# A change to a kernel

A Trainium2 kernel in Tile. Each change is traced through the code before it is run; then its result is given, and at the end why.

## The inputs

From the reference program:

~~~python
D_MODEL = 1024
BATCH = 1
SEQ = 1024
DEPTH = 1
GRID_W = 64
CTX_LEN = 256
N_MIXERS = 3
N_MOD = 6
NORM_EPS = 1e-6
FFN_HIDDEN = ((8 * D_MODEL + 3 * 256 - 1) // (3 * 256)) * 256
S5_GROUP_CH = 16
S5_GROUPS = D_MODEL // S5_GROUP_CH
S5_STATE = 64
SSD_D_INNER = 2 * D_MODEL
SSD_HEADDIM = 64
SSD_HEADS = SSD_D_INNER // SSD_HEADDIM
SSD_GROUPS = 8
SSD_HPG = SSD_HEADS // SSD_GROUPS
SSD_STATE = 128
SSD_CONV = 5
SSD_CHUNK = 128
SSD_BC_DIM = 2 * 2 * SSD_GROUPS * SSD_STATE
SSD_CONV_DIM = SSD_D_INNER + SSD_BC_DIM
SSD_IN_DIM = SSD_D_INNER + SSD_CONV_DIM + 2 * SSD_HEADS
NA_HEADS = 16
NA_HEAD_DIM = D_MODEL // NA_HEADS
NA_ROWS = 8
NA_COLS = 16
N_S5 = (DEPTH + N_MIXERS - 1) // N_MIXERS
N_SSD = (DEPTH + N_MIXERS - 2) // N_MIXERS
N_NA = (DEPTH + N_MIXERS - 3) // N_MIXERS
kernel_name = "hybrid_s5_ssd_natten_prefix_dit"
F32 = jnp.float32
~~~

The reference program's inputs, by name, type and shape:

~~~text
x: float32 [1, 1024, 1024]
c: float32 [1, 1024]
ctx: float32 [1, 256, 1024]
c_ctx: float32 [1024]
ada_w: float32 [1, 1024, 6144]
ada_b: float32 [1, 6144]
norm_mix: float32 [1, 1024]
norm_ffn: float32 [1, 1024]
norm_final: float32 [1024]
ffn_w1: float32 [1, 1024, 2816]
ffn_w3: float32 [1, 1024, 2816]
ffn_w2: float32 [1, 2816, 1024]
s5_lam_re: float32 [1, 2, 64, 64]
s5_lam_im: float32 [1, 2, 64, 64]
s5_log_step: float32 [1, 2, 64]
s5_b_re: float32 [1, 2, 64, 64, 16]
s5_b_im: float32 [1, 2, 64, 64, 16]
s5_c_re: float32 [1, 2, 64, 16, 64]
s5_c_im: float32 [1, 2, 64, 16, 64]
s5_d: float32 [1, 1024]
s5_w_glu: float32 [1, 1024, 1024]
s5_b_glu: float32 [1, 1024]
ssd_w_in: float32 [0, 1024, 8256]
ssd_conv_w: float32 [0, 5, 6144]
ssd_conv_b: float32 [0, 6144]
ssd_dt_bias: float32 [0, 2, 32]
ssd_a_log: float32 [0, 2, 32]
ssd_d: float32 [0, 32]
ssd_norm: float32 [0, 2048]
ssd_w_out: float32 [0, 2048, 1024]
na_w_qkv: float32 [0, 1024, 3072]
na_w_o: float32 [0, 1024, 1024]
na_rpb: float32 [0, 16, 15, 31]
~~~

## The kernel

This version passes the check below. Parts that the changes do not touch are left out, as marked.

~~~python
import math
from contextlib import ExitStack
import numpy as np
import concourse.bass as bass
import concourse.tile as tile
from concourse import mybir
F32 = mybir.dt.float32
R32 = mybir.dt.float32r
I32 = mybir.dt.int32
AF = mybir.ActivationFunctionType
OP = mybir.AluOpType
AX = mybir.AxisListType
P = 128
D = 1024
# ... lines 15 to 18 left out
T = 8
G = 64
HC = 16
# ... lines 22 to 30 left out
def s5_ffn_kernel(tc, a, out):
    nc = tc.nc
    V, S, E, PE, SY = nc.vector, nc.scalar, nc.gpsimd, nc.tensor, nc.sync
    ctx = ExitStack()
    with ctx:
        ctx.enter_context(tc.manual_schedule())
        sb = ctx.enter_context(tc.tile_pool(name="sb", bufs=1))
        def region(tag, kb, dt=F32):
            return sb.tile([P, int(kb * 256)], dt, tag=tag, name=tag)
        def view(reg, kb, shape, parts=P):
            off = int(round(kb * 256))
            n = int(np.prod(shape))
            v = reg[:parts, off:off + n]
            if len(shape) > 1:
                names = "abcdef"[:len(shape)]
                v = v.rearrange(f"p ({' '.join(names)}) -> p {' '.join(names)}",
                                **{k: d for k, d in zip(names, shape)})
            return v
        R0 = region("r0", 7)
        RA = region("ra", 80.5)
        RU1, RU2 = region("ru1", 25), region("ru2", 15)
        C01, C23 = region("c01", 32), region("c23", 32)
        RXa, RXc = region("rxa", 8), region("rxc", 8)
        def bc(ap, axis, n):
            sh = list(ap.shape)
            sh.insert(axis, n)
            return ap.unsqueeze(axis).to_broadcast(sh)
        def tt(o, x, y, op, eng=V):
            eng.tensor_tensor(out=o, in0=x, in1=y, op=op)
        def stt(o, x, s, y, op0, op1, eng=V):
            eng.scalar_tensor_tensor(out=o, in0=x, scalar=s, in1=y, op0=op0, op1=op1)
        def ts(o, x, s1, op0, s2=None, op1=None, eng=V):
            if op1 is None:
                eng.tensor_scalar(out=o, in0=x, scalar1=s1, scalar2=None, op0=op0)
            else:
                eng.tensor_scalar(out=o, in0=x, scalar1=s1, scalar2=s2, op0=op0, op1=op1)
        MUL, ADD, SUB = OP.mult, OP.add, OP.subtract
        pos = [0.0]
        def small(shape, parts=P):
            v = view(R0, pos[0], shape, parts)
# ... lines 71 to 83 stand in the diff
        PSTR = RA.ap[0][0]
        def slots(s0, s1, swap=False):
            return bass.AP(tensor=RA.tensor, offset=RA.offset + s0 * P + (G if swap else 0),
                           ap=[[PSTR, P], [-G if swap else G, 2], [(s1 - s0) * P + 32, 2], [1, 32]])
        UB = [view(RU1 if b < 5 else RU2, 5 * b if b < 5 else 5 * (b - 5), [8, 160]) for b in range(8)]
        def Ug(g):
            return UB[g // 8][:, g % 8]
        YA, YB = view(RU1, 0, [3, T, 256]), view(RU2, 0, [T, 256])
        def Yq(q):
            return YA[:, q] if q < 3 else YB
        CL = [view(C01, 0, [2, 16, 8, HC]), view(C01, 16, [2, 16, 8, HC]),
              view(C23, 0, [2, 16, 8, HC]), view(C23, 16, [2, 16, 8, HC])]
        psA = tc.tile_pool(name="psA", bufs=1, space=bass.MemoryType.PSUM, reuse_waits="tile")
        pA = psA.__enter__()
        def pw(shape=(4, P)):
# ... lines 99 to 128 stand in the diff
        ts(k1, lst, LOG2E, MUL, MAGIC, ADD)
        tt(k2, lre, lre, MUL)
        ts(k1, k1, MAGIC, SUB, -127.0, OP.max)
        tt(k3, lim, lim, MUL)
        ts(k1, k1, 127.0, OP.min)
        tt(k2, k2, k3, ADD)
        stt(r1, k1, -LN2H, lst, MUL, ADD)
# ... lines 136 to 166 left out
        for j in range(5, 0, -1):
            stt(sn, sn, SC[j], u2, ADD, MUL)
            stt(cs, cs, CC[j + 1], u2, ADD, MUL)
        stt(sn, sn, 1.0, r2, ADD, MUL)
        stt(cs, cs, CC[1], u2, ADD, MUL)
# ... lines 172 to 179 stand in the diff
        stt(qi, pp, 1.0, q1, ADD, MUL)
        tt(pr, pr, q2, ADD)
        tt(r1, qi, lim, MUL)
        ts(PW[:, 0, 0], pr, 1.0, ADD)
        tt(r2, pr, lre, MUL)
        tt(sn, qi, lre, MUL)
        tt(cs, pr, lim, MUL)
        tt(r1, r1, r2, ADD)
# ... lines 188 to 190 left out
        def cmul(o, x, y, m, eng, tmp):
            a_, b_ = tmp[:, 0, :m], tmp[:, 1, :m]
            yr, yi = (bc(bc(y[:, i], 1, 2), 1, m) for i in range(2))
            tt(a_, x, yr, MUL, eng)
            tt(b_, x[:, :, ::-1], yi, MUL, eng)
            tt(o[:, :, 0], a_[:, :, 0], b_[:, :, 0], SUB, eng)
            tt(o[:, :, 1], a_[:, :, 1], b_[:, :, 1], ADD, eng)
        cmul(PW[:, 1:2], PW[:, 0:1], PW[:, 0], 1, V, cva)
        cmul(CP[:, 1:2], CP[:, 0:1], PW[:, 0], 1, V, cva)
        cmul(PW[:, 3:4], PW[:, 1:2], PW[:, 1], 1, V, cva)
        cmul(CP[:, 2:4], CP[:, 0:2], PW[:, 1], 2, V, cva)
        cmul(CP[:, 4:8], CP[:, 0:4], PW[:, 3], 4, V, cva)
# ... lines 203 to 209 stand in the diff
            sl = slice(64 * d, 64 * d + 64)
# ... lines 211 to 236 stand in the diff
        def bl_mul(hb):
            b, d = divmod(hb, 2)
# ... lines 239 to 245 stand in the diff
        def bl_tr(hb):
            b, d = divmod(hb, 2)
            t1 = BLt[hb % 2][0]
            for j in range(2):
                pt = pw()
                for i in range(4):
# ... lines 252 to 306 stand in the diff
            tt(uc, ctxT[:, gs], bc(rsc, 1, 8), MUL, E)
            tt(uc, uc, bc(cols[:, 1, 1, gs], 2, 32), MUL, E)
            tt(uc, uc, bc(cols[:, 1, 0, gs], 2, 32), ADD, E)
        def u_lat(b):
            for g4 in (2 * b, 2 * b + 1):
                pt = pw()
                for i in range(4):
                    PE.transpose(pt[:, i], X[:, 4 * g4 + i].rearrange("p s h -> p (s h)"), ident)
# ... lines 315 to 321 left out
        def sums(hb):
            b, d = divmod(hb, 2)
            for j in range(4):
                w = Win[(2 * hb + j // 2) % 8]
                pp_ = pw([512])
                pv = pp_[:, 0:320].rearrange("p (r c) -> p r c", r=2)
                for ri in range(2):
                    for gp in range(2):
                        i = 2 * (j % 2) + gp
# ... lines 331 to 350 stand in the diff
        for hb in range(16):
            sums(hb)
# ... lines 353 to 543 stand in the diff
        def gt(k, half):
            pt = pe8([4, P])
            for i in range(4):
                PE.transpose(pt[:, i], Yq(k // 2)[:, 4 * half + i, (k % 2) * P:(k % 2) * P + P], ident)
            h_, l_ = GH[half]
            S.copy(h_[:, :, k], pt)
# ... lines 550 to 570 stand in the diff
        GH[1] = (view(GR, 0, [4, 8, P]), view(GR, 16, [4, 8, P]))
        WR = [(view(GR, 32 + 16 * i, [8 * 256]), view(GR, 40 + 16 * i, [8 * 256])) for i in range(2)]
        W2R = [(view(GR, 64 + 8 * i, [D]), view(GR, 68 + 8 * i, [D])) for i in range(2)]
        BGh, BGl, ones2 = view(GR, 72, [D], parts=1), view(GR, 76, [D], parts=1), view(GR, 64, [P], parts=1)
        x2 = view(C23, 0, [T, D])
        for h in range(4):
            SY.dma_start(x2[:, 2 * h:2 * h + 2], xr[:, 2 * h:2 * h + 2])
# ... lines 578 to 580 left out
        S.copy(ones2, epsc[0:1, 1:2].to_broadcast([1, P]))
        def split(raw, hl):
            S.copy(hl[0], raw)
            tt(hl[1], raw, hl[0].bitcast(F32), SUB)
        def load_glu(cq):
            SY.dma_start(wraw.rearrange("p (k n) -> p k n", k=8),
                         a["w_glu"][:, cq * 256:(cq + 1) * 256].rearrange("(k p) n -> p k n", p=P))
# ... lines 588 to 594 stand in the diff
        def gh_(s):
            h_, l_ = GH[s // 4]
            return h_[:, s % 4], l_[:, s % 4]
        sg = [view(RU2, 8 + i, [256]) for i in range(2)]
        jk = view(RU2, 10, [256])
        ui = [0]
        def glu_unit(cq, s):
            wH, wL = (w.rearrange("p (k n) -> p k n", k=8) for w in WR[cq % 2])
            cs_ = slice(cq * 256, cq * 256 + 256)
            h_, l_ = gh_(s)
# ... lines 605 to 628 left out
        def h2t(s, pool):
            def xb(k):
                return Yq(k // 2)[:, s, (k % 2) * P:(k % 2) * P + P]
            h_, l_ = gh_(s)
            for kk in range(2):
                pt = pool([4, P])
                for i in range(4):
                    PE.transpose(pt[:, i], xb(4 * kk + i), ident)
                for i in range(4):
                    k = 4 * kk + i
                    if i % 2:
                        ts(xb(k), pt[:, i], mod2[:, 1, k:k + 1], MUL, mod2[:, 0, k:k + 1], ADD)
                    else:
                        S.activation(xb(k), pt[:, i], AF.Identity, bias=mod2[:, 0, k:k + 1], scale=mod2[:, 1, k:k + 1])
            hv = YA[:, :, s].rearrange("p q (k n) -> p q k n", k=2)
            h6, l6 = (t[:, 0:6].rearrange("p (q k) n -> p q k n", k=2) for t in (h_, l_))
            S.copy(h6, hv)
            tt(l6, hv, h6.bitcast(F32), SUB)
            hv = YB[:, s].rearrange("p (k n) -> p k n", k=2)
            S.copy(h_[:, 6:8], hv)
            tt(l_[:, 6:8], hv, h_[:, 6:8].bitcast(F32), SUB)
# ... lines 650 to 652 left out
        for cq in range(4):
            if cq < 3:
                load_glu(cq + 1)
            for s in range(T):
# ... lines 657 to 662 left out
                if cq == 3 and s >= 5:
                    h2t(s - 5, pe8)
        rms_half(1)
        h2t(3, pe8)
        psE.__exit__(None, None, None)
        psF = tc.tile_pool(name="psF", bufs=1, space=bass.MemoryType.PSUM, reuse_waits="tile")
        pF = psF.__enter__()
        def pf(shape):
            return pF.tile([P] + list(shape), F32, tag="dn", name="pd", bufs=4)
        NG = 3
        GRi = region("ru1", 25, R32)
        gr = [(view(GRi, 8 * i, [D]), view(GRi, 8 * i + 4, [D])) for i in range(NG)]
        w2raw = view(RU2, 0, [D])
        tmp = [view(RU2, 4 + 2 * i, [512]) for i in range(2)]
        def load2(ft):
            SY.dma_start(w2raw, a["w2"][ft * P:(ft + 1) * P])
            tt(w2raw, w2raw, MB[:, 1], MUL)
            split(w2raw, W2R[ft % 2])
        def up(ft, n):
            wH, wL = (w.rearrange("p (w k n) -> p w k n", w=2, k=8) for w in WR[ft % 2])
            ghh, ghl = gr[ft % NG]
            h_, l_ = GH[n]
            ps_ = []
            for w in range(2):
                pu = pF.tile([P, 512], F32, tag=f"u{w}{n}", name="pu")
                ps_.append(pu)
                for k in range(8):
                    PE.matmul(pu, wH[:, w, k], h_[:, :, k], start=k == 0, stop=False)
                    PE.matmul(pu, wH[:, w, k], l_[:, :, k], start=False, stop=False)
                    PE.matmul(pu, wL[:, w, k], h_[:, :, k], start=False, stop=k == 7)
            t = tmp[n]
            S.activation(t, ps_[0], AF.Silu)
            tt(t, ps_[1], t, MUL)
            ns = slice(512 * n, 512 * n + 512)
            S.copy(ghh[:, ns], t)
            tt(ghl[:, ns], t, ghh[:, ns].bitcast(F32), SUB)
        def down(fts, last):
            for s in range(T):
                for n in range(2):
                    pd = pf([512])
                    ns = slice(512 * n, 512 * n + 512)
                    cs_ = slice(s * P, s * P + P)
                    for i, ft in enumerate(fts):
                        ghh, ghl = gr[ft % NG]
                        wH, wL = W2R[ft % 2]
# ... lines 708 to 714 left out
        NFb = view(RXa, 0, [D])
        SY.dma_start(NFb, a["norm_final"].to_broadcast([P, D]))
        junk2 = view(RXc, 0, [D])
        def fin(s):
            S.activation(junk2, x2[:, s], AF.Square, accum_out=fss[:, s:s + 1])
            S.activation(frs[:, s:s + 1], fss[:, s:s + 1], AF.Sqrt, bias=epsc[:, 0:1], scale=1.0 / D)
            V.reciprocal(frs[:, s:s + 1], frs[:, s:s + 1])
# ... lines 722 to 739 stand in the diff
            if 2 * p + 2 < NFT:
                up(2 * p + 2, 0)
                up(2 * p + 2, 1)
            down([2 * p, 2 * p + 1], p == NFT // 2 - 1)
# ... lines 744 to 748 left out
def layouts(i):
    f = {k: np.asarray(v) for k, v in i.items()}
    c = np.ascontiguousarray
    a = {}
    ident = np.eye(P, dtype=np.float32)
    blk = np.kron(np.eye(8, dtype=np.float32), np.ones((HC, HC), np.float32))
    pat = np.tile(np.eye(HC, dtype=np.float32), (8, 1))
# ... lines 756 to 785 stand in the diff
    a["w13"] = c(w.transpose(3, 2, 0, 1, 4))
    a["w2"] = c(f["ffn_w2"][0])
    a["norm_final"] = c(f["norm_final"].reshape(1, D))
    return a
# ... lines 790 to 802 left out
~~~

## The check

Each version is built for the chip and then run in the instruction-level simulator with its race detector on. The run must end, and the outputs must be finite and agree with the reference within bounds. A version can fail by a data race, a semaphore race, a deadlock, NaN or inf, wrong values, a read of memory that it has not written, or a refusal by the build. The simulator fills memory that was never written with NaN and refuses most reads of bytes that still belong to an earlier tile. Tile gives a tile its slot at its first write; tiles of one tag take their slots in the order in which the code first writes them, while other ready work may be reordered; a deadlock over slots is found when the kernel is built. The race detector takes semaphore waits and drains, with what follows from them, as order. Queue order serves between TensorE's matmuls and transposes, except in the row-tile case below; on another engine it does not order a compute instruction's write after an earlier compute instruction's read, whatever the distance. It also counts as data races, when nothing orders them, two engines on one PSUM bank and 32-partition quadrant, reads included; two matmuls from different row tiles of one tiling mode into one bank and quadrant; and two Pool instructions in which different Q7 cores both read or both write the same 16 partitions, the cores being counted from each operand's start partition. A wait on an engine's compute instruction covers its earlier compute instructions. Most reads of SBUF or PSUM bytes last written under another tensor's name are refused, padding included.

## Change 1, to the kernel above

~~~diff
--- before.py
+++ after.py
@@ -71,13 +71,20 @@
             pos[0] += int(np.prod(shape)) / 256
             assert pos[0] <= 7, pos[0]
             return v
-        ident, blk, pat, sgn = small([P]), small([P]), small([HC]), small([4])
+        cpk = small([2 * P + P + HC + 4 + T + 16 + 16])
+        ident, blk, sel = (cpk[:, i * P:(i + 1) * P] for i in range(3))
+        o_ = 3 * P
+        pat, sgn, msk = cpk[:, o_:o_ + HC], cpk[:, o_ + HC:o_ + HC + 4], cpk[:, o_ + HC + 4:o_ + HC + 12]
+        sc2 = cpk[:, o_ + HC + 12:o_ + HC + 28].rearrange("p (k r) -> p k r", r=2)
+        dcol = cpk[:, o_ + HC + 28:o_ + HC + 44]
+        modb = small([6, T])
+        nrm = small([2, T])
         cols = small([2, 2, G])
-        LL, LI = small([2, 2, G]), small([2, G])
-        st2 = small([2, G])
+        LS = small([2, 3, G])
         KD = small([4, 4, HC])
-        sc2, scs, dcol = small([8, 2]), small([8, 2]), small([16])
-        ss, rstd, rsc, mod2, epsc = small([T]), small([T]), small([32]), small([2, 8]), small([2])
+        scs = small([8, 2])
+        ss, rstd, rsc, mod2, epsc = small([T]), small([T]), small([32]), small([2, T]), small([2])
+        mcol = small([4, T])
         ssq, ss2, rt = small([T, 4]), small([T]), small([T])
         fss, frs = small([T]), small([T])
         ST = view(RA, 0, [161, 2, 2, 32])
@@ -99,30 +106,32 @@
             return pA.tile([P] + list(shape), F32, tag="w", name="pw", bufs=4)
         lamp = view(RU2, 0, [3, P])
         SY.dma_start(lamp, a["lam"])
-        S.dma_start(sc2, a["c2"])
-        cpk = R0[:, 0:P + P + HC + 4]
         S.dma_start(cpk, a["cpk"])
-        S.dma_start(dcol, a["dcol"])
-        GN = view(RXc, 0, [3, HC], parts=64)
-        S.dma_start(GN, a["gn"])
-        BXY = view(C01, 0, [2, P, HC])
-        for d in range(2):
-            SY.dma_start(BXY[:, :, d * 64:(d + 1) * 64], a["bxy"][:, :, d * 64:(d + 1) * 64])
+        S.dma_start(modb, a["modb"])
+        S.dma_start(nrm, a["nrm"])
+        BXY = view(C01, 0, [2, 2, 2, 32, HC])
+        for h in range(2):
+            SY.dma_start(BXY[:, h], a["bxy"][:, h])
         X = view(RA, 0, [G, T, HC])
         xr = a["x"].rearrange("(c s) d -> c s d", s=T)
         for h in range(4):
             SY.dma_start(X[:, 16 * h:16 * h + 16], a["xg"][:, 16 * h:16 * h + 16])
-        ctxT = view(RA, 32, [G, 32])
-        SY.dma_start(ctxT, a["ctxT"])
         stage = [view(RA, 48 + 8 * i, [2048]) for i in range(4)]
         adaw = a["ada_w"]
         for k in range(4):
             SY.dma_start(stage[k], adaw[k * P:(k + 1) * P, 0:2048])
+        ctxT = view(RA, 32, [G, 32])
+        SY.dma_start(ctxT, a["ctxT"])
         def t_(i):
             return view(RU2, 1.5 + 0.5 * i, [P])
         V.memset(epsc[:, 0:1], EPS)
         V.memset(epsc[:, 1:2], 1.0)
         S.activation(scs, sc2, AF.Silu)
+        junk = view(RA, 40, [2048])
+        for s in range(T):
+            S.activation(junk[:, :D].rearrange("p (g h) -> p g h", h=HC), X[:, :, s], AF.Square,
+                         accum_out=ss[:, s:s + 1])
+        S.activation(rstd, ss, AF.Sqrt, bias=epsc[:, 0:1], scale=1.0 / D)
         lre, lim, lst = lamp[:, 0], lamp[:, 1], lamp[:, 2]
         dt, al, be, k1, k2, k3, r1, p1, r2, u2, sn, cs, q1, q2, pw2, kp, rp, pp, pw3 = [t_(i) for i in range(19)]
         E7 = [1 / 5040, 1 / 720, 1 / 120, 1 / 24, 1 / 6, 0.5, 1.0]
@@ -172,8 +181,13 @@
         stt(q2, sn, -2.0, sn, MUL, MUL)
         stt(q1, cs, 1.0, sn, ADD, MUL)
         ts(q1, q1, 2.0, MUL)
-        PW = view(RU1, 0, [9, 2, P])
-        CP = view(RU1, 9, [T, 2, P])
+        PW = view(RU1, 0, [12, 2, P])
+        CP = view(RU1, 12, [T, 2, P])
+        LTa = pA.tile([P, 512], F32, tag="r0", name="lta")
+        LTb = pA.tile([P, 512], F32, tag="r1", name="ltb")
+        st1, st2 = (t[:, 384:512].rearrange("p (r d g) -> p r d g", r=2, d=2) for t in (LTa, LTb))
+        LQ = [t.rearrange("p (r e) -> p r e", e=G) for t in (LTa[:, 0:192], LTa[:, 192:384], LTb[:, 0:192], LTb[:, 192:384])]
+        LQ.append(LS[:, 1])
         cva, cvb = view(C23, 0, [2, 4, 2, P]), view(C23, 16, [2, 4, 2, P])
         pr, qi = u2, PW[:, 0, 1]
         stt(pr, q2, 1.0, pp, ADD, MUL)
@@ -203,7 +217,8 @@
         cmul(PW[:, 2:3], PW[:, 1:2], PW[:, 0], 1, E, cvb)
         cmul(PW[:, 4:7], PW[:, 0:3], PW[:, 3], 3, E, cvb)
         cmul(PW[:, 7:8], PW[:, 3:4], PW[:, 3], 1, E, cvb)
-        cmul(PW[:, 8:9], PW[:, 7:8], PW[:, 7], 1, E, cvb)
+        for p in range(7, 11):
+            cmul(PW[:, p + 1:p + 2], PW[:, p:p + 1], PW[:, p], 1, E, cvb)
         LB = view(C23, 8, [2, T, P])
         LC = view(RXa, 0, [2, T, P])
         for d in range(2):
@@ -211,26 +226,20 @@
             cp_ = CP[:, ::-1, :, sl] if d == 0 else CP[:, :, :, sl]
             S.copy(LB[:, 0, :, sl], cp_[:, :, 0])
             ts(LB[:, 1, :, sl], cp_[:, :, 1], sgn[:, 0:1], MUL)
-        junk = view(RA, 40, [2048])
-        for s in range(T):
-            S.activation(junk[:, :D].rearrange("p (g h) -> p g h", h=HC), X[:, :, s], AF.Square,
-                         accum_out=ss[:, s:s + 1])
-        sqc = junk.rearrange("p (g c) -> p g c", c=32)
-        S.activation(sqc, ctxT, AF.Square)
-        S.activation(rstd, ss, AF.Sqrt, bias=epsc[:, 0:1], scale=1.0 / D)
-        pss = pw([512])
-        for i in range(4):
-            PE.matmul(pss, blk, junk[:, i * 512:(i + 1) * 512], start=i == 0, stop=i == 3)
         for d in range(2):
             sl = slice(64 * d, 64 * d + 64)
             pc = PW[:, 0:8, :, sl] if d == 0 else PW[:, 7::-1, :, sl]
             S.activation(LC[:, 0, :, sl], pc[:, :, 0], AF.Copy, scale=sgn[:, 1:2])
             S.activation(LC[:, 1, :, sl], pc[:, :, 1], AF.Copy, scale=-1.0)
-        for gp in range(2):
-            pv = PW[64 * gp:64 * gp + 64, 7:9].rearrange("p k r (d g) -> p (k r) d g", d=2)
-            S.copy(LL[64 * gp:64 * gp + 64].rearrange("p k r (d g) -> p (k r) d g", d=2), pv[:, :, :, gp::2])
-        S.activation(LI[:, 0], LL[:, 0, 1], AF.Copy, scale=-1.0)
-        S.copy(LI[:, 1], LL[:, 0, 1])
+        for p in range(5):
+            for gp in range(2):
+                o = LQ[p][64 * gp:64 * gp + 64]
+                v = PW[64 * gp:64 * gp + 64, 7 + p].rearrange("p r (d g) -> p r d g", d=2)[:, :, :, gp::2]
+                S.copy(o[:, 0::2].rearrange("p r (d g) -> p r d g", d=2), v)
+                S.activation(o[:, 1].rearrange("p (d g) -> p d g", d=2), v[:, 1], AF.Copy, scale=-1.0)
+        S.copy(LS[:, 0], LQ[0])
+        sqc = junk.rearrange("p (g c) -> p g c", c=32)
+        S.activation(sqc, ctxT, AF.Square)
         BLt = [(view(C01, 16 + 8 * i, [8, T, HC]), view(C01, 20 + 8 * i, [8, T, HC])) for i in range(2)]
         Win = [view(C23, 2 * i, [4, P]) for i in range(4)] + [view(C23, 16 + 2 * i, [4, P]) for i in range(4)]
         BB = view(C23, 24, [2, G, HC])
@@ -239,7 +248,7 @@
             es = slice(64 * d + 8 * b, 64 * d + 8 * b + 8)
             for i in range(2):
                 l_ = bc(LB[:, i, :, es].rearrange("p s g -> p g s"), 3, HC)
-                tt(BLt[hb % 2][i], bc(BXY[:, i, es], 2, T), l_, MUL)
+                tt(BLt[hb % 2][i], bc(BXY[:, b // 4, i, d, 8 * (b % 4):8 * (b % 4) + 8], 2, T), l_, MUL)
         def bl_add(hb):
             t1, t2 = BLt[hb % 2]
             tt(t1, t1, t2, ADD, E)
@@ -252,55 +261,42 @@
                     PE.transpose(pt[:, i], t1[:, 4 * j + i].rearrange("p s h -> p (s h)"), ident)
                 S.copy(Win[(2 * hb + j) % 8], pt)
             S.copy(BB[:, d, 8 * b:8 * b + 8], t1[:, :, 7 if d == 0 else 0])
-        rows = [pA.tile([P, 512], F32, tag=f"r{i}", name="row") for i in range(4)]
+        pc = pA.tile([P, 2, T, 2], F32, tag="r3", name="pc")
         def ada1(k):
             st = stage[k % 4]
             if k >= 4:
                 SY.dma_start(st, adaw[k * P:(k + 1) * P, 0:2048])
-            for i in range(4):
-                PE.matmul(rows[i][:2], scs[:, k], st[:, i * 512:(i + 1) * 512], start=k == 0, stop=k == 7)
+            for j in range(16):
+                PE.matmul(pc[:, j // 8, j % 8], st[:, j * P:(j + 1) * P], scs[:, k], start=k == 0 and j == 0, stop=k == 7)
         def bl_make(hb):
             if hb < 16:
                 bl_mul(hb)
                 bl_add(hb)
-        bl_make(0)
-        bl_make(1)
         V.reciprocal(rstd, rstd)
         for s in range(T):
             ts(X[:, :, s], X[:, :, s], rstd[:, s:s + 1], MUL)
-        V.tensor_reduce(rsc, pss.rearrange("p (g c) -> p c g", c=32), AX.X, ADD)
-        S.activation(rsc, rsc, AF.Sqrt, bias=epsc[:, 0:1], scale=1.0 / D)
-        V.reciprocal(rsc, rsc)
+        bl_make(0)
+        bl_make(1)
         for hb in range(4):
             ada1(2 * hb)
             ada1(2 * hb + 1)
             bl_tr(hb)
             bl_make(hb + 2)
-        RW = view(RU1, 17, [G, 2, HC], parts=2)
-        GM = view(RXc, 0.25, [2, 2, HC], parts=64)
-        GD = view(RXc, 1, [4, T, HC], parts=64)
+        pss = pw([512])
         for i in range(4):
-            g0 = 32 * (i % 2)
-            o = RW[:, g0:g0 + 32, i // 2]
-            r_ = rows[i][:2].rearrange("r (g h) -> r g h", h=HC)
-            if i % 2:
-                V.tensor_copy(o, r_)
-            else:
-                S.copy(o, r_)
-        for r in range(2):
-            SY.dma_start(GM[:, r].rearrange("g b h -> g (b h)"), RW[r:r + 1].rearrange("o g b h -> o g (b h)"))
-        tt(GM, GM, bc(GN[:, 0:2], 1, 2), ADD)
-        stt(GM[:, :, 1], GM[:, :, 1], 1.0, bc(GN[:, 2], 1, 2), ADD, MUL)
-        V.tensor_copy(GD, bc(GM.rearrange("p a b h -> p (a b) h"), 2, T))
-        pcol = pw([4, G])
-        for i in range(4):
-            PE.transpose(pcol[:, i], GD[:, i].rearrange("p s h -> p (s h)"), ident[:64, :64])
-        V.tensor_copy(cols.rearrange("p r b g -> p (r b) g"), pcol)
+            PE.matmul(pss, blk, junk[:, i * 512:(i + 1) * 512], start=i == 0, stop=i == 3)
+        V.tensor_reduce(rsc, pss.rearrange("p (g c) -> p c g", c=32), AX.X, ADD)
+        S.activation(rsc, rsc, AF.Sqrt, bias=epsc[:, 0:1], scale=1.0 / D)
+        V.reciprocal(rsc, rsc)
+        cb = view(RXc, 0, [2, 2, T])
+        mx = view(RXc, 1, [2, 2, G])
+        tt(cb, pc.rearrange("p b j r -> p r b j"), bc(modb[:, 0:2], 1, 2), ADD)
+        stt(cb[:, :, 1], cb[:, :, 1], 1.0, bc(nrm[:, 0], 1, 2), ADD, MUL)
+        tt(mx.rearrange("p r b (j g) -> p (r b j) g", g=T), bc(cb.rearrange("p r b j -> p (r b j)"), 2, T), bc(msk, 1, 32), MUL)
+        pcol = pw([2, 2, G])
+        PE.matmul(pcol, sel, mx, start=True, stop=True)
+        V.tensor_copy(cols, pcol)
         stt(KD.rearrange("p q g h -> p (q g) h"), bc(pat, 1, 16), 1.0, bc(dcol, 2, HC), MUL, MUL)
-        LT = pA.tile([P, 3, 2, G], F32, tag="r3", name="LT")
-        S.copy(LT[:, 0], bc(LL[:, 1, 0], 1, 2))
-        S.activation(LT[:, 1, 0], LL[:, 1, 1], AF.Copy, scale=-1.0)
-        S.copy(LT[:, 1, 1], LL[:, 1, 1])
         def u_ctx(b):
             uc = UB[b][:, :, 0:32]
             gs = slice(8 * b, 8 * b + 8)
@@ -331,20 +327,33 @@
                         PE.matmul(pv[64 * gp:64 * gp + 64, ri], w[:, i, 64 * ri:64 * ri + 64],
                                   Ug(8 * b + 2 * j + gp), start=True, stop=True)
                 S.copy(ST[:, 0:160, :, d, 4 * b + j].rearrange("p j r -> p r j"), pv)
-        def rot(dst, src, e0, eng, tmps):
+        def rot(dst, src, lq, e0, eng, tmps, out=None):
             n, ne = dst.shape[1], dst.shape[3]
             ta, tb = (t[:, :2 * n * ne].rearrange("p (s r e) -> p s r e", r=2, e=ne) for t in tmps)
-            tt(ta, src, bc(bc(LL[:, 0, 0, e0:e0 + ne], 1, 2), 1, n), MUL, eng)
-            tt(tb, src[:, :, ::-1], bc(LI[:, :, e0:e0 + ne], 1, n), MUL, eng)
+            tt(ta, src, bc(bc(lq[:, 0, e0:e0 + ne], 1, 2), 1, n), MUL, eng)
+            tt(tb, src[:, :, ::-1], bc(lq[:, 1:3, e0:e0 + ne], 1, n), MUL, eng)
             tt(dst, dst, ta, ADD, eng)
-            tt(dst, dst, tb, ADD, eng)
-        ptmp = {E: [view(RXc, 3 + 2.5 * i, [640]) for i in range(2)],
-                V: [view(C01, 16 + 2.5 * i, [640]) for i in range(2)]}
+            tt(out if out is not None else dst, dst, tb, ADD, eng)
+        ptmp = {V: [view(RXc, i, [256]) for i in range(2)], E: [view(RXc, 2 + i, [256]) for i in range(2)]}
+        ttmp = [[view(C01, 8 * h + 2 * i, [512]) for i in range(2)] for h in range(2)]
         def pair(hb, eng):
             b, d = divmod(hb, 2)
-            ev, od = ST[:, 0:160:2, :, d, 4 * b:4 * b + 4], ST[:, 1:160:2, :, d, 4 * b:4 * b + 4]
-            src, dst = (ev, od) if d == 0 else (od, ev)
-            rot(dst, src, 32 * d + 4 * b, eng, ptmp[eng])
+            gs = slice(4 * b, 4 * b + 4)
+            o, i = (33, 32) if d == 0 else (96, 97)
+            rot(ST[:, o:o + 63:2, :, d, gs], ST[:, i:i + 63:2, :, d, gs],
+                LQ[0] if eng is V else LS[:, 0], 32 * d + 4 * b, eng, ptmp[eng])
+        def ctx_tree(h):
+            gs = slice(16 * h, 16 * h + 16)
+            for p in range(5):
+                w = 2 << p
+                for d in range(2):
+                    o, i = (w - 1, w // 2 - 1) if d == 0 else (0, w // 2)
+                    rot(ST[:, o:32:w, :, d, gs], ST[:, i:32:w, :, d, gs], LQ[p], 32 * d + 16 * h, V, ttmp[h],
+                        ST[:, 160:161, :, 1, gs] if p == 4 and d == 1 else None)
+        Cs = [view(RXc, 4, [2, 2, 16, HC]), view(RXc, 0, [2, 2, 16, HC])]
+        def cs_load(q):
+            S.dma_start(Cs[q % 2], a["cxy"][:, :, :, 16 * q:16 * q + 16])
+        cs_load(0)
         for b in range(8):
             u_ctx(b)
             u_lat(b)
@@ -353,191 +362,191 @@
             if hb < 12:
                 bl_tr(hb + 4)
                 bl_make(hb + 6)
-            if 1 <= hb < 15:
-                pair(hb - 1, E)
-        pair(14, V)
-        pair(15, E)
-        Cs = view(RXc, 0, [2, 2, 16, HC])
-        ct = view(RXc, 4, [8, T, HC])
-        KX = view(RA, 8, [4, 15, HC])
-        KQ = view(RA, 0, [16, P])
-        BB3 = view(RA, 12, [2, 16, HC])
-        kf = [pA.tile([P, 4, 112], F32, tag=f"r{d}", name="kf") for d in range(2)]
-        k0 = pA.tile([P, 4, HC], F32, tag="r2", name="k0")
-        for z in (kf[0], kf[1], k0):
-            V.memset(z, 0.0)
-        def cl_gen(q, eng):
-            SY.dma_start(Cs, a["cxy"][:, :, :, 16 * q:16 * q + 16])
+            if hb >= 1:
+                pair(hb - 1, E if hb % 2 else V)
+            if hb == 9:
+                ctx_tree(0)
+        pair(15, V)
+        cs_load(1)
+        ctx_tree(1)
+        KQ = view(RA, 0, [8, P])
+        KX = view(RA, 4, [4, 15, HC])
+        BB3 = view(RA, 7.75, [2, 16, HC])
+        Csg = view(RA, 9.75, [2, 16, HC])
+        ctE = view(RA, 11.75, [4, T, HC])
+        kt = pA.tile([P, 2, 240], F32, tag="r2", name="kt")
+        V.memset(kt, 0.0)
+        def cl_gen(q, eng, ct):
+            n = ct.shape[1]
             for d in range(2):
-                for hf in range(2):
-                    es = slice(64 * d + 16 * q + 8 * hf, 64 * d + 16 * q + 8 * hf + 8)
-                    o = CL[q][:, d, 8 * hf:8 * hf + 8]
-                    def l_(i):
-                        return bc(LC[:, i, :, es].rearrange("p s g -> p g s"), 3, HC)
+                for g0 in range(0, 16, n):
+                    es = slice(64 * d + 16 * q + g0, 64 * d + 16 * q + g0 + n)
+                    o = CL[q][:, d, g0:g0 + n]
                     for i, dst in enumerate((o, ct)):
-                        cs_ = Cs[:, i, d, 8 * hf:8 * hf + 8]
-                        tt(dst, bc(cs_, 2, T), l_(i), MUL, eng)
+                        tt(dst, bc(Cs[q % 2][:, i, d, g0:g0 + n], 2, T),
+                           bc(LC[:, i, :, es].rearrange("p s g -> p g s"), 3, HC), MUL, eng)
                     tt(o, o, ct, ADD, eng)
-            S.activation(Cs[:, 0], Cs[:, 0], AF.Copy, scale=sgn[:, 1:2])
         def bb(q, d, gl):
             return BB[:, d, 16 * q + gl] if q < 3 else BB3[:, d, gl]
-        def k_zero(q):
-            for gq in range(4):
-                for gi in range(4):
-                    gl = gi * 4 + gq
+        def k_mats(q):
+            S.activation(Csg, Cs[q % 2][:, 0], AF.Copy, scale=sgn[:, 1:2])
+            for hq in range(2):
+                for g_ in range(2):
+                    for gi in range(4):
+                        gq = 2 * hq + g_
+                        gl = gi * 4 + gq
+                        kv = kt[32 * gi:32 * gi + HC, g_]
+                        tp = (0, 32 * gi)
+                        PE.matmul(kv[:, 112:128], ident[:, 32 * gi:32 * gi + HC], KD[:, q, gq], start=True, stop=False, tile_position=tp)
+                        for d in range(2):
+                            PE.matmul(kv[:, 112:128], bb(q, d, gl), Csg[:, d, gl], start=False, stop=d == 1, tile_position=tp)
+                        PE.matmul(kv[:, 0:112], bb(q, 1, gl), CL[q][:, 1, gl, 1:8], start=True, stop=True, tile_position=tp)
+                        PE.matmul(kv[:, 128:240], bb(q, 0, gl), CL[q][:, 0, gl, 0:7], start=True, stop=True, tile_position=tp)
+                S.copy(KX[:, 2 * hq:2 * hq + 2].rearrange("p g t h -> p g (t h)"), kt)
+        def windows(h8):
+            for s in range(T):
+                for g2 in range(2):
+                    gi = 2 * h8 + g2
+                    SY.dma_start(
+                        KQ[s * HC:(s + 1) * HC, 4 * g2:4 * g2 + 4],
+                        KX[32 * gi:32 * gi + 16, :, 7 - s:15 - s].rearrange("p g t h -> p g (t h)"))
+        def intra(q, h8):
+            pis = []
+            for g4 in range(2):
+                pi = pw([4, T, HC])
+                for i in range(4):
+                    PE.matmul(pi[:, i].rearrange("p t h -> p (t h)"), Ug(16 * q + 8 * h8 + 4 * g4 + i)[:, 32:160],
+                              KQ[:, 4 * g4 + i], start=True, stop=True)
+                pis.append(pi)
+            return pis
+        def step(lq, in0, in1, o0, o1):
+            l_ = lq.rearrange("p r (d g) -> p r d g", d=2)
+            tt(st1, slots(in0, in1), bc(l_[:, 0], 1, 2), MUL)
+            tt(st2, slots(in0, in1, True), l_[:, 1:3], MUL)
+            tt(slots(o0, o1), st1, slots(o0, o1), ADD)
+            tt(slots(o0, o1), st2, slots(o0, o1), ADD)
+        MB = view(RXa, 0, [2, D])
+        pm = pA.tile([P, 4, T], F32, tag="r3", name="pm")
+        stg = [view(C23, 16 + 2 * i, [512]) for i in range(4)]
+        ada_list = [(b, h, k) for b in range(4) for h in range(2) for k in range(8)]
+        ada_at = [0, 0]
+        def ada_load(n):
+            for i in range(ada_at[0], min(ada_at[0] + n, 64)):
+                b, h, k = ada_list[i]
+                c0 = (2 + b) * D + 512 * h
+                SY.dma_start(stg[i % 4], adaw[k * P:(k + 1) * P, c0:c0 + 512])
+            ada_at[0] = min(ada_at[0] + n, 64)
+        def ada(n):
+            for i in range(ada_at[1], min(ada_at[1] + n, 64)):
+                if ada_at[0] <= i:
+                    ada_load(1)
+                b, h, k = ada_list[i]
+                for j in range(4):
+                    PE.matmul(pm[:, b, 4 * h + j:4 * h + j + 1], stg[i % 4][:, j * P:(j + 1) * P], scs[:, k, 0:1],
+                              start=i == 0 and j == 0, stop=k == 7)
+            ada_at[1] = min(ada_at[1] + n, 64)
+        def mod_cols():
+            S.copy(mcol, pm)
+            tt(mcol, mcol, modb[:, 2:6], ADD, E)
+            S.copy(mod2[:, 0], mcol[:, 1])
+            tt(mod2[:, 1], mcol[:, 2], epsc[:, 1:2].to_broadcast([P, T]), ADD, E)
+            tt(mod2[:, 1], mod2[:, 1], nrm[:, 1], MUL, E)
+            for i, b in enumerate((0, 3)):
+                for h in range(2):
+                    pb = pw()
+                    for j in range(4):
+                        PE.matmul(pb[:, j], mcol[:, b, 4 * h + j:4 * h + j + 1].to_broadcast([P, P]), ident, start=True, stop=True)
+                    S.copy(MB[:, i, 512 * h:512 * h + 512].rearrange("p (j n) -> p j n", j=4), pb)
+        ftmp = [view(RXa, 2 * i, [512]) for i in range(2)]
+        def fill(q, d):
+            gs = slice(8 * q, 8 * q + 8)
+            o, i = (32, 31) if d == 0 else (97, 98)
+            rot(ST[:, o:o + 63:2, :, d, gs], ST[:, i:i + 63:2, :, d, gs], LS[:, 0], 32 * d + 8 * q, E, ftmp)
+        HSr = [view(RXc, 4 * i, [8, P]) for i in range(2)]
+        eacc = [view(RU2, 8 + 2 * i, [4, T, HC]) for i in range(2)]
+        def restack(q, h8, late, eng):
+            g0 = 8 * q + 4 * h8
+            for d in range(2):
+                c0 = 64 * (d ^ late)
+                t0 = (31 if d == 0 else 33) + c0
+                for gp in range(2):
+                    for ri in range(2):
+                        src = ST[64 * gp:64 * gp + 64, t0:t0 + 64, ri, d, g0:g0 + 4].rearrange("p j g -> p g j")
+                        dst = HSr[h8][64 * ri:64 * ri + 64, gp:8:2, c0:c0 + 64]
+                        if eng[d] is S:
+                            S.copy(dst, src)
+                        else:
+                            eng[d].tensor_copy(dst, src)
+        def outputs(q, h8, late, pool):
+            pos_ = []
+            for g4 in range(2):
+                po = pool([4, T, HC])
+                pos_.append(po)
+                for i in range(4):
+                    gl = 4 * g4 + i
                     for d in range(2):
-                        PE.matmul(k0[32 * gi:32 * gi + HC, gq], bb(q, d, gl), Cs[:, 0, d, gl],
-                                  start=d == 0, stop=d == 1, tile_position=(0, 32 * gi))
-        def k_zero_evac(q):
-            tt(KD[:, q], k0, KD[:, q], ADD)
-        def k_rest(q):
-            for gq in range(4):
-                for gi in range(4):
-                    gl = gi * 4 + gq
-                    for d in range(2):
-                        PE.matmul(kf[d][32 * gi:32 * gi + HC, gq], bb(q, d, gl),
-                                  CL[q][:, d, gl, 0:7] if d == 0 else CL[q][:, d, gl, 1:8],
-                                  start=True, stop=True, tile_position=(0, 32 * gi))
-            S.copy(KX[:, :, 8:15].rearrange("p g t h -> p g (t h)"), kf[0])
-            S.copy(KX[:, :, 0:7].rearrange("p g t h -> p g (t h)"), kf[1])
-            S.copy(KX[:, :, 7], KD[:, q])
-            for s in range(T):
-                for gi in range(4):
-                    SY.dma_start(
-                        KQ[s * HC:(s + 1) * HC, 4 * gi:4 * gi + 4],
-                        KX[32 * gi:32 * gi + 16, :, 7 - s:15 - s].rearrange("p g t h -> p g (t h)"))
-        def intra(q):
-            pis = []
-            for g4 in range(4):
-                pi = pw([4, T, HC])
-                pis.append(pi)
-                for i in range(4):
-                    PE.matmul(pi[:, i].rearrange("p t h -> p (t h)"), Ug(16 * q + 4 * g4 + i)[:, 32:160],
-                              KQ[:, 4 * g4 + i], start=True, stop=True)
-            for g4, pi in enumerate(pis):
-                S.copy(Yq(q)[:, :, 64 * g4:64 * g4 + 64].rearrange("p t (g h) -> p g t h", g=4), pi)
+                        c0 = 64 * (d ^ late)
+                        PE.matmul(po[c0:c0 + 64, i].rearrange("p t h -> p (t h)"), HSr[h8][:, gl, c0:c0 + 64],
+                                  CL[q][:, d, 8 * h8 + gl].rearrange("p t h -> p (t h)"), start=True, stop=True)
+            return pos_
+        def yview(q, h8, g4):
+            c0 = 128 * h8 + 64 * g4
+            return Yq(q)[:, :, c0:c0 + 64].rearrange("p t (g h) -> p g t h", g=4)
+        def early(q, h8):
+            restack(q, h8, 0, (S, S))
+            for g4, po in enumerate(outputs(q, h8, 0, pw)):
+                S.copy(eacc[g4], po)
+                y = yview(q, h8, g4)
+                tt(y, y, eacc[g4], ADD, E)
+        def k_and_intra(q):
+            k_mats(q)
+            windows(0)
+            ada(4)
+            pis = intra(q, 0)
+            windows(1)
+            ada(4)
+            pis += intra(q, 1)
+            for i, pi in enumerate(pis):
+                S.copy(yview(q, i // 2, i % 2), pi)
+        ct0 = view(C23, 4, [8, T, HC])
+        ct1 = view(C23, 0, [8, T, HC])
+        S.copy(BB3, BB[:, :, 48:64])
+        cl_gen(0, E, ct0)
+        cl_gen(1, V, ct1)
+        for k in range(32):
+            step(LQ[1], 31 + 2 * k, 160 - 2 * k, 33 + 2 * k, 158 - 2 * k)
+        ada(12)
+        k_and_intra(0)
+        cs_load(2)
+        cl_gen(2, E, ctE)
+        k_and_intra(1)
+        cs_load(3)
+        ada(12)
+        k_and_intra(2)
+        ada(64)
+        cl_gen(3, E, ctE)
         for q in range(2):
-            cl_gen(q, V)
-            k_zero(q)
-            k_zero_evac(q)
-        def step(in0, in1, o0, o1, s0, s1):
-            tt(LT[:, 2].rearrange("p r (d g) -> p r d g", d=2), slots(in0, in1), LT[:, 0].rearrange("p r (d g) -> p r d g", d=2), MUL)
-            tt(st2.rearrange("p r (d g) -> p r d g", d=2), slots(in0, in1, True), LT[:, 1].rearrange("p r (d g) -> p r d g", d=2), MUL)
-            tt(LT[:, 2], LT[:, 2], st2, ADD)
-            tt(slots(o0, o1), LT[:, 2].rearrange("p r (d g) -> p r d g", d=2), slots(s0, s1), ADD)
-        for k in range(1, 16):
-            o1 = 30 - 2 * k
-            step(2 * k - 1, o1 + 2, 2 * k + 1, o1 if k < 15 else 160, 2 * k + 1, o1)
-        S.copy(BB3, BB[:, :, 48:64])
-        cl_gen(2, E)
-        MB = view(RXa, 0, [2, D])
-        stg = [view(RXc, 4 * i, [2, 512]) for i in range(2)]
-        M16 = view(RA, 14, [P], parts=16)
-        N16 = view(RA, 14.5, [2, P], parts=16)
-        unit = [0]
-        def ada_unit(b, hf):
-            c0 = (2 + b) * D + 512 * hf
-            m = 1 if b in (1, 2) else P
-            pm = pw([512])[:m]
-            for k2_ in range(5):
-                st = stg[unit[0] % 2]
-                unit[0] += 1
-                if k2_ < 4:
-                    SY.dma_start(st, adaw[256 * k2_:256 * k2_ + 256, c0:c0 + 512].rearrange("(k p) n -> p k n", p=P))
-                    for k in range(2):
-                        lt = scs[:, 2 * k2_ + k, 0:1]
-                        PE.matmul(pm, lt if m == 1 else lt.to_broadcast([P, P]), st[:, k],
-                                  start=k2_ == 0 and k == 0, stop=False)
-                else:
-                    SY.dma_start(st[0:1, 0], a["ada_b"][:, c0:c0 + 512])
-                    PE.matmul(pm, epsc[0:1, 1:2].to_broadcast([1, m]), st[0:1, 0], start=False, stop=True)
-            if m == 1:
-                mt = MB[0:1, 1, 512 * hf:512 * hf + 512]
-                S.copy(mt, pm)
-                r0 = (b - 1) * 8 + 4 * hf
-                SY.dma_start(M16[r0:r0 + 4], mt.rearrange("o (k f) -> o k f", f=P))
-            else:
-                S.copy(MB[:, 0 if b == 0 else 1, 512 * hf:512 * hf + 512], pm)
-        def mod_cols():
-            tt(M16, M16, N16[:, 1], ADD)
-            tt(M16, M16, N16[:, 0], MUL)
-            pm2 = pw([16])
-            PE.transpose(pm2, M16, ident[:16, :16])
-            S.copy(mod2.rearrange("p b k -> p (b k)"), pm2)
-        k_rest(0)
-        intra(0)
-        k_rest(1)
-        intra(1)
-        k_zero(2)
-        SY.dma_start(N16, a["n16"])
-        ftmp = {E: [view(RU2, 8 + 2 * i, [512]) for i in range(2)],
-                V: [view(RA, 2 * i, [512]) for i in range(2)]}
-        def fill(q, d, lo, hi, eng):
-            b0, b1 = (32, 31) if d == 0 else (33, 34)
-            gs = slice(8 * q, 8 * q + 8)
-            dst = ST[:, b0 + 2 * lo:b0 + 2 * hi - 1:2, :, d, gs]
-            src = ST[:, b1 + 2 * lo:b1 + 2 * hi - 1:2, :, d, gs]
-            rot(dst, src, 32 * d + 8 * q, eng, ftmp[eng])
-        for k in range(63):
-            step(31 + 2 * k, 160 - 2 * k, 33 + 2 * k, 158 - 2 * k, 33 + 2 * k, 158 - 2 * k)
-            if k == 20:
-                k_zero_evac(2)
-                k_rest(2)
-                cl_gen(3, E)
-                intra(2)
-                k_zero(3)
-            if k == 34:
-                k_zero_evac(3)
-                k_rest(3)
-                intra(3)
-                for q in range(4):
-                    for d in range(2):
-                        fill(q, d, 32 * d, 32 * d + 32, E)
-                for b in (1, 2):
-                    for hf in range(2):
-                        ada_unit(b, hf)
-            if k == 56:
-                mod_cols()
-                for b in (0, 3):
-                    for hf in range(2):
-                        ada_unit(b, hf)
+            for d in range(2):
+                fill(q, d)
+        k_and_intra(3)
+        for q in range(4):
+            if q >= 2:
+                for d in range(2):
+                    fill(q, d)
+            for h8 in range(2):
+                early(q, h8)
+        mod_cols()
+        for k in range(64, 127):
+            step(LQ[0], 31 + k, 160 - k, 32 + k, 159 - k)
         psA.__exit__(None, None, None)
         psE = tc.tile_pool(name="psE", bufs=1, space=bass.MemoryType.PSUM, reuse_waits="tile")
         pE = psE.__enter__()
         def pe8(shape, tag="e", bufs=8):
             return pE.tile([P] + list(shape), F32, tag=tag, name="pe", bufs=bufs)
-        HSr = [view(RA, 0, [2, 8, P]), view(RXc, 0, [2, 8, P])]
-        def restack(q, h8):
-            hs = HSr[h8]
-            for d in range(2):
-                for gp in range(2):
-                    for ri in range(2):
-                        g0 = 8 * q + 4 * h8
-                        t0 = 31 if d == 0 else 33
-                        src = ST[64 * gp:64 * gp + 64, t0:t0 + 128, ri, d, g0:g0 + 4].rearrange("p j g -> p g j")
-                        dst = hs[64 * ri:64 * ri + 64, d, gp:8:2]
-                        if d == 0:
-                            S.copy(dst, src)
-                        else:
-                            V.tensor_copy(dst, src)
-        def outputs(q, h8):
-            pos_ = []
-            for g4 in range(2):
-                po = pe8([4, T, HC])
-                pos_.append(po)
-                for i in range(4):
-                    gl = 4 * g4 + i
-                    for d in range(2):
-                        PE.matmul(po[:, i].rearrange("p t h -> p (t h)"), HSr[h8][:, d, gl],
-                                  CL[q][:, d, 8 * h8 + gl].rearrange("p t h -> p (t h)"),
-                                  start=d == 0, stop=d == 1)
-            return pos_
         def add_gelu(q, h8, pos_):
             for g4 in range(2):
-                c0 = 128 * h8 + 64 * g4
-                yv = Yq(q)[:, :, c0:c0 + 64]
-                y4 = yv.rearrange("p t (g h) -> p g t h", g=4)
-                tt(y4, pos_[g4], y4, ADD)
+                y = yview(q, h8, g4)
+                tt(y, pos_[g4], y, ADD)
             yv = Yq(q)[:, :, 128 * h8:128 * h8 + 128]
             S.activation(yv, yv, AF.Gelu_apprx_tanh)
         GH = [None, None]
@@ -550,21 +559,20 @@
             tt(l_[:, :, k], pt, h_[:, :, k].bitcast(F32), SUB)
         pend = None
         for q in range(4):
-            fill(q, 0, 32, 64, V)
-            fill(q, 1, 0, 32, E)
             for h8 in range(2):
-                restack(q, h8)
-                po = outputs(q, h8)
+                restack(q, h8, 1, (S, V))
+                po = outputs(q, h8, 1, pe8)
                 if pend:
                     add_gelu(*pend)
                 pend = (q, h8, po)
             if q == 1:
                 G0 = region("c01", 32, R32)
                 GH[0] = (view(G0, 0, [4, 8, P]), view(G0, 16, [4, 8, P]))
-            if q >= 2:
-                for k in range(3 if q == 2 else 0):
+            if q == 2:
+                for k in range(3):
                     gt(k, 0)
-                for k in range(3, 5) if q == 3 else ():
+            if q == 3:
+                for k in range(3, 6):
                     gt(k, 0)
         add_gelu(*pend)
         GR = region("ra", 80.5, R32)
@@ -588,7 +596,7 @@
             split(wraw, WR[cq % 2])
         load_glu(0)
         split(BGr, (BGh, BGl))
-        for k in range(5, 8):
+        for k in range(6, 8):
             gt(k, 0)
         for k in range(8):
             gt(k, 1)
@@ -722,18 +730,20 @@
             stt(x2[:, s], x2[:, s], frs[:, s:s + 1], NFb, MUL, MUL)
             SY.dma_start(out.rearrange("(c s) d -> c s d", s=T)[:, s], x2[:, s])
         load13(1)
-        for s in range(4, 8):
-            if s == 4:
-                up0 = up
+        up(0, 0)
+        for s in range(4, 6):
             h2t(s, pf)
-        up(0, 0)
+        up(1, 0)
+        for s in range(6, 8):
+            h2t(s, pf)
         up(0, 1)
         load2(0)
         load2(1)
         for p in range(NFT // 2):
             if 2 * p + 2 < NFT:
                 load13(2 * p + 2)
-            up(2 * p + 1, 0)
+            if p > 0:
+                up(2 * p + 1, 0)
             up(2 * p + 1, 1)
             if 2 * p + 3 < NFT:
                 load13(2 * p + 3)
@@ -756,30 +766,26 @@
     sg = np.zeros((P, 4), np.float32)
     sg[:64, 0], sg[64:, 0] = -1, 1
     sg[:64, 1], sg[64:, 1] = 1, -1
-    a["cpk"] = c(np.concatenate([ident, blk, pat, sg], 1))
+    sel = np.tile(np.eye(HC, dtype=np.float32), (8, 8))
+    msk = np.kron(np.eye(8, dtype=np.float32), np.ones((HC, 1), np.float32))
+    cc = np.stack([f["c"].reshape(8, P), f["c_ctx"].reshape(8, P)]).transpose(2, 1, 0).reshape(P, 16)
+    dd = f["s5_d"].reshape(4, 4, 4, HC)
+    dd = np.broadcast_to(dd.transpose(1, 3, 0, 2)[:, None], (4, 2, HC, 4, 4)).reshape(P, 16)
+    a["cpk"] = c(np.concatenate([ident, blk, sel, pat, sg, msk, cc, dd], 1))
+    a["modb"] = c(f["ada_b"].reshape(6, 8, P).transpose(2, 0, 1))
+    a["nrm"] = c(np.stack([f["norm_mix"].reshape(8, P), f["norm_ffn"].reshape(8, P)]).transpose(2, 0, 1))
     tr = lambda t: np.tile(t[0].reshape(P, NS).T, (2, 1))
     ls = np.broadcast_to(f["s5_log_step"][0].reshape(1, P), (P, P))
     a["lam"] = c(np.stack([tr(f["s5_lam_re"]), tr(f["s5_lam_im"]), ls], 1))
-    a["c2"] = c(np.stack([f["c"].reshape(8, P), f["c_ctx"].reshape(8, P)]).transpose(2, 1, 0))
-    dd = f["s5_d"].reshape(4, 4, 4, HC)
-    dd = np.broadcast_to(dd.transpose(1, 3, 0, 2)[:, None], (4, 2, HC, 4, 4))
-    a["dcol"] = c(dd.reshape(P, 16))
     br, bi = (f[n][0].reshape(P, NS, HC).transpose(1, 0, 2) for n in ("s5_b_re", "s5_b_im"))
-    a["bxy"] = c(np.stack([np.concatenate([br, bi]), np.concatenate([bi, br])], 1))
+    bxy = np.stack([np.concatenate([br, bi]), np.concatenate([bi, br])], 1).reshape(P, 2, 2, 2, 32, HC)
+    a["bxy"] = c(bxy.transpose(0, 3, 1, 2, 4, 5))
     cr, ci = (f[n][0].transpose(3, 0, 1, 2) for n in ("s5_c_re", "s5_c_im"))
     a["cxy"] = c(np.stack([np.concatenate([cr, ci]), np.concatenate([ci, cr])], 1))
     a["x"] = c(f["x"][0])
     a["xg"] = c(f["x"].reshape(P, T, G, HC).transpose(0, 2, 1, 3))
     a["ctxT"] = c(f["ctx"].reshape(32, T, G, HC).transpose(1, 3, 2, 0).reshape(P, G, 32))
     a["ada_w"] = c(f["ada_w"][0])
-    a["ada_b"] = c(f["ada_b"])
-    ab = f["ada_b"].reshape(6, G, HC)
-    a["gn"] = c(np.stack([ab[0], ab[1], f["norm_mix"].reshape(G, HC)], 1))
-    n16 = np.zeros((16, 2, P), np.float32)
-    n16[:8, 0] = 1
-    n16[8:, 0] = f["norm_ffn"].reshape(8, P)
-    n16[8:, 1] = 1
-    a["n16"] = n16
     a["w_glu"] = c(f["s5_w_glu"][0])
     a["b_glu"] = c(f["s5_b_glu"])
     w = np.stack([f["ffn_w1"][0], f["ffn_w3"][0]]).reshape(2, 8, P, NFT, P)
~~~

### Trace

1. Hunks in order.
- `small` list: `cpk` (444 floats), `modb`, `nrm`, `LS`, `mcol` in R0.
- Loads: `modb`, `nrm`, `BXY` split by `b//4`, `ctxT` later, `junk` squares earlier.
- `PW` 12 rows, `CP` at RU1 12 KiB; `LTa`/`LTb` on tags r0, r1; `LQ`, `st1`, `st2`.
- `cmul` up to index 11; `LQ` copies replace `LL`/`LI`.
- `ada1` into `pc` (r3); `pcol` by `sel`; `rot` takes `lq`.
- `pair` on half the latents, `ctx_tree`, `Cs` double buffered in RXc.
- `kt` (r2), `KX`, `KQ`, `Csg`, `ctE` in RA 0 to 13.75 KiB; `pm` (r3), `stg` in C23.
- 32 double steps, 63 single steps, `early`, late `restack`/`outputs`; `gt` order.
- FFN start: `up(0, 0)` and `up(1, 0)` moved among the `h2t` calls.
- `layouts` to match.

2. R0: 444+48+16+256+384+256+16+8+8+32+16+2+32+32+8+8+8+8 = 1582 floats of 1792. The assertion `pos[0] <= 7` holds. The cpk columns are ident, blk, sel, pat, sg, msk, cc, dd: 128·3+16+4+8+16+16 = 444, and the slices at 384, 400, 404, 412, 428 agree.

3. Are the modulation columns right? In `pc`, column pair j holds channels 128j+m. Only k=0, j=0 has `start`, so at k=0 the other columns find clear bits and overwrite, as the Trainium skill's PSUM page states. `sel[k,m]` is 1 where k%16 = m%16 and `msk[k,g]` where k//16 = g, so `pcol[m, r, b, 8j+g]` is the value of channel 16(8j+g)+m%16. That is the layout `u_ctx` reads.

4. `LQ[p]` takes `PW[7+p]`, squared each time: 8, 16, 32, 64, 128 token powers. Rows are real, −imag, imag. `o[:, 0::2]` fills 0 and 2, `o[:, 1]` fills 1, for both `gp`, so nothing is unwritten. Each V op has one PSUM tensor input; E receives `LS[:, 0]`, in SBUF.

5. Scan. `ctx_tree` p=0: slots 1,3..31 from 0,2..30; p=4: 31 from 15, and backward 0 with 16 into slot 160. Temporaries need 2·16·16 = 512, which fits. Double steps k=0: 31→33, 160→158; k=31: 93→95, 98→96. `fill` supplies 32..94 and 97..159. Single steps k=64: 95→96 and 96→95; k=126: 157→158 and 34→33. Early restack reads 31..94 and 97..160, late reads 95..158 and 33..96. All are produced.

6. Does the RA scratch overwrite live states? `ctE` ends at 13.75 KiB; slot 31 begins at 15.5 KiB. Slots 0 to 30 are dead after `ctx_tree(1)`. `KX` ends at 7.75, `BB3` at 9.75, `Csg` at 11.75: disjoint.

7. `kt` holds 480 floats in one bank. The centre group of each `kv` stops before the next `start=True`, so no open group loses its bits. The `V.memset(kt, 0.0)` covers the rows that the copy reads and no matmul writes. `windows(h8)` puts `gi=2*h8+g2` at `4*g2`, as `intra` reads it.

8. PSUM tags in psA: w (4), r0..r3, eight banks. `k_and_intra` holds four `pi` tiles and asks for no fifth before its copies. `pm` follows `pc`, whose last reader is `tt(cb, ...)`, earlier in the code.

9. `ada`: 12, 20, 28, 40, 48, then 64; all before `S.copy(mcol, pm)`. `stg` at C23 16..24 is finished before `cl_gen(3, ...)` writes 16..32, and q=3 reads `BB3`. `ftmp` in RXa begins after the last `LC` read. These close.

10. `G0` on tag c01 is first written by `gt(0, 0)` at q=2. `CL[0]` and `CL[1]` are last read by `outputs` at q=1. `gt(5, 0)` needs `add_gelu(2, 1)`, issued at q=3, h8=0. `GR` on tag ra is first written after the last `restack`, and `HSr` is in RXc. Closed.

11. FFN start. New order: `up(0, 0)`, `h2t(4)`, `h2t(5)`, `up(1, 0)`, `h2t(6)`, `h2t(7)`, `up(0, 1)`. Is the input of `up(0, 0)` ready? It reads `GH[0]`, tokens s=0..3, and `h2t(3, pe8)` is done. The inputs are sound.

12. Where does `up(0, 0)` write? `S.copy(ghh[:, ns], t)` goes to `gr[0]`, a view of `GRi = region("ru1", 25, R32)`. This is a second tile of tag ru1 in a pool with `bufs=1`, and it gets the one slot at its first write. No printed line writes `GRi` before this. The old holder is `RU1`, which must have been released after all its accessors.

13. Is RU1 still used after `up(0, 0)`? `h2t(4, pf)` calls `xb(k)` = `Yq(k // 2)[:, s, ...]`, and `Yq(0..2)` is `YA`, a view of `RU1`. It reads it in `PE.transpose`, writes it by `ts` and `S.activation(xb(k), ...)`, and reads it as `hv = YA[:, :, s]`. The same holds for s=5, 6, 7. Before the change all four calls preceded `up(0, 0)`; now all follow it.

14. Follow the cycle. `S.copy(ghh[:, ns], t)` waits for release of `RU1`. The release waits for the `h2t(4..7)` accesses, among them `S.activation(xb(k), ...)` and `S.copy(h6, hv)`, later on the same ScalarE queue under `manual_schedule`. The copy cannot pass, so the later instructions never issue. Could a reorder save it? `up(1, 0)` sits between `h2t(5)` and `h2t(6)`, and code order on ScalarE is kept by the manual schedule, so no escape is printed.

15. A second fault lies behind it: `tmp[0]` is RU2 4..6 KiB, and `YB[:, 4]`, `YB[:, 5]` are RU2 4..6 KiB. `S.activation(t, ps_[0], AF.Silu)` would destroy the last quarter of tokens s=4 and 5 before `h2t` reads it, giving wrong values. These are views of one tile, so dependency tracking orders them without complaint.

16. Weighing: the slot cycle on tag ru1 is certain and is found while building, before values can be compared. The overwrite of `YB` would appear only in a run. The forecast is a deadlock over the ru1 slot.

Verdict before the run: it deadlocks (chance of passing: 4 in 100).

### Result

The version deadlocked.

~~~text
DeadlockException: Deadlock detected!
Tile ru1_4490 (needed by I-4547, InstTensorCopy from kernel.py::705) is waiting for a slot of tag 'ru1' (without tag= or offset=, a tile's tag is its name) of pool 'sb' (bufs=1); all of that tag's slots are held by ru1_62.
Tile pd_4647 (needed by I-4648, InstMatmult from kernel.py::644) is waiting for a slot of tag 'dn' of pool 'psF' (bufs=4); all of that tag's slots are held by pd_4549, pd_4558, pd_4571, pd_4580.
If the tiles on a line above must be live at the same time, raise bufs= for their tag or give some of them another tag.
  line 805, in kernel: with tile.TileContext(nc) as tc:
~~~

## Why change 1 failed

Another version passed the same check. Against the failing version (the hunks that bear on the fault; 4 others are left out):

~~~diff
--- before.py
+++ after.py
@@ -678,32 +679,35 @@
         def pf(shape):
             return pF.tile([P] + list(shape), F32, tag="dn", name="pd", bufs=4)
         NG = 3
-        GRi = region("ru1", 25, R32)
-        gr = [(view(GRi, 8 * i, [D]), view(GRi, 8 * i + 4, [D])) for i in range(NG)]
+        gr = []
         w2raw = view(RU2, 0, [D])
         tmp = [view(RU2, 4 + 2 * i, [512]) for i in range(2)]
         def load2(ft):
             SY.dma_start(w2raw, a["w2"][ft * P:(ft + 1) * P])
             tt(w2raw, w2raw, MB[:, 1], MUL)
             split(w2raw, W2R[ft % 2])
-        def up(ft, n):
+        def up_mm(ft, n, b):
             wH, wL = (w.rearrange("p (w k n) -> p w k n", w=2, k=8) for w in WR[ft % 2])
-            ghh, ghl = gr[ft % NG]
             h_, l_ = GH[n]
             ps_ = []
             for w in range(2):
-                pu = pF.tile([P, 512], F32, tag=f"u{w}{n}", name="pu")
+                pu = pF.tile([P, 512], F32, tag=f"u{w}{b}", name="pu")
                 ps_.append(pu)
                 for k in range(8):
                     PE.matmul(pu, wH[:, w, k], h_[:, :, k], start=k == 0, stop=False)
                     PE.matmul(pu, wH[:, w, k], l_[:, :, k], start=False, stop=False)
                     PE.matmul(pu, wL[:, w, k], h_[:, :, k], start=False, stop=k == 7)
+            return ps_
+        def up_act(ft, n, ps_):
+            ghh, ghl = gr[ft % NG]
             t = tmp[n]
             S.activation(t, ps_[0], AF.Silu)
             tt(t, ps_[1], t, MUL)
             ns = slice(512 * n, 512 * n + 512)
             S.copy(ghh[:, ns], t)
             tt(ghl[:, ns], t, ghh[:, ns].bitcast(F32), SUB)
+        def up(ft, n):
+            up_act(ft, n, up_mm(ft, n, n))
         def down(fts, last):
             for s in range(T):
                 for n in range(2):
@@ -730,12 +734,17 @@
             stt(x2[:, s], x2[:, s], frs[:, s:s + 1], NFb, MUL, MUL)
             SY.dma_start(out.rearrange("(c s) d -> c s d", s=T)[:, s], x2[:, s])
         load13(1)
-        up(0, 0)
+        first = [up_mm(0, 0, 0)]
         for s in range(4, 6):
             h2t(s, pf)
-        up(1, 0)
+        first.append(up_mm(1, 0, 1))
         for s in range(6, 8):
             h2t(s, pf)
+        GRi = region("ru1", 25, R32)
+        for i in range(NG):
+            gr.append((view(GRi, 8 * i, [D]), view(GRi, 8 * i + 4, [D])))
+        for ft in range(2):
+            up_act(ft, 0, first[ft])
         up(0, 1)
         load2(0)
         load2(1)
~~~

`GRi = region("ru1", 25, R32)` is a second tile of tag `ru1` in pool `sb`, which has `bufs=1`. It gets its slot at its first write, likely `S.copy(ghh[:, ns], t)` in `up(0, 0)`, the `InstTensorCopy` I-4547. The slot is held by ru1_62, which is `RU1`.

`RU1` is released only after its last accessor. The change put `up(0, 0)` before `h2t(4)` to `h2t(7)`, and these still read and write `YA`, a view of `RU1`. Their `S.activation(xb(k), ...)` stand behind the waiting copy on ScalarE, so the release never comes.

The second line of the message follows. `h2t(4)` and `h2t(5)` take two `dn` tiles each, four in all, and their evacuations are stuck. pd_4647, likely the first tile of `h2t(6)`, finds no slot.

The deciding rules are slot at first write and release after all accessors, together with the code order that `manual_schedule` keeps on ScalarE, which holds the older tile's accesses behind the waiting write. The message names the held slot.

The repair splits `up` into `up_mm`, which writes only PSUM, and `up_act`. It calls `up_act(ft, 0, first[ft])` after `h2t(7)`, so `ghh` is first written when `RU1` has no accessor left. Tag `u{w}{b}` gives both early results their own banks. This cures the order. In the kernel before the change, all four `h2t` calls stood before `up(0, 0)`.

On a chip. The build stops while the instructions are being ordered, so no program exists and nothing reaches a chip.

The trace in hindsight. The forecast was right, by the real cause. Steps 12 to 14 decided it: the one `ru1` slot, the later `YA` accesses and the ScalarE order. Step 14 takes program order on ScalarE from the name `manual_schedule`, whose code is not printed; the message bears it out. It did not foresee the `dn` line, which is a consequence.

Step 15's second fault stands by arithmetic: `tmp[0]` and `YB[:, 4]`, `YB[:, 5]` are both RU2 4 to 6 KiB. It was not run. The passing version lacks it, since `up_act` writes `tmp[0]` only after `h2t(7)`. The result alone does not settle the values in steps 2 to 10, because the build stopped first.

To carry over. When a call is moved ahead of others, find the first write of every tile it touches; if that tile shares a `bufs=1` tag with an older one, check that no access to the older tile, through any view, now comes later in the code.
